# A change to a kernel

A Trainium2 kernel in Tile. Each change is traced through the code before it is run; then its result is given, and at the end why.

## The inputs

From the reference program:

~~~python
D_MODEL = 1024
BATCH = 1
SEQ = 1024
DEPTH = 1
EXPAND = 2
D_MIX = EXPAND * D_MODEL
D_SSD = D_MIX // 2
D_MLA = D_MIX - D_SSD
SSD_HEAD_DIM = 64
SSD_HEADS = D_SSD // SSD_HEAD_DIM
SSD_GROUPS = 2
SSD_HPG = SSD_HEADS // SSD_GROUPS
SSD_STATE = 128
CONV_WIDTH = 4
CHUNK = 128
MLA_HEADS = 8
QK_NOPE = 64
QK_ROPE = 32
QK_DIM = QK_NOPE + QK_ROPE
V_HEAD = D_MLA // MLA_HEADS
Q_LORA = 384
KV_LORA = 256
ROPE_THETA = 10000.0
Q_BLOCK = 128
D_FF = 2816
N_MOD = 9
EPS = 1e-6
D_CONV = D_SSD + 2 * SSD_GROUPS * SSD_STATE
IN_WIDTHS = (D_SSD, D_SSD, SSD_GROUPS * SSD_STATE, SSD_GROUPS * SSD_STATE,
             SSD_HEADS, Q_LORA, KV_LORA, QK_ROPE)
D_IN_PROJ = sum(IN_WIDTHS)
IN_SPLITS = tuple(int(v) for v in np.cumsum(IN_WIDTHS)[:-1])
kernel_name = "hymba_ssd_mla_macaron_adaln"
~~~

The reference program's inputs, by name, type and shape:

~~~text
x: float32 [1, 1024, 1024]
c: float32 [1, 1024]
positions: int32 [1, 1024]
w_ada: float32 [1, 1024, 9216]
b_ada: float32 [1, 9216]
norm_ffn1: float32 [1, 1024]
ffn1_w_gate: float32 [1, 1024, 2816]
ffn1_w_up: float32 [1, 1024, 2816]
ffn1_w_down: float32 [1, 2816, 1024]
norm_mix: float32 [1, 1024]
w_in: float32 [1, 1024, 3248]
conv_w: float32 [1, 4, 1536]
conv_b: float32 [1, 1536]
dt_bias: float32 [1, 16]
a_log: float32 [1, 16]
d_skip: float32 [1, 16]
ssd_norm_w: float32 [1, 1024]
q_norm_w: float32 [1, 384]
w_uq: float32 [1, 384, 768]
kv_norm_w: float32 [1, 256]
w_ukv: float32 [1, 256, 1536]
mla_norm_w: float32 [1, 1024]
w_out: float32 [1, 2048, 1024]
norm_ffn2: float32 [1, 1024]
ffn2_w_gate: float32 [1, 1024, 2816]
ffn2_w_up: float32 [1, 1024, 2816]
ffn2_w_down: float32 [1, 2816, 1024]
norm_final: float32 [1024]
~~~

## The kernel

This version passes the check below. Parts that the changes do not touch are left out, as marked.

~~~python
import itertools
import math
from contextlib import ExitStack, nullcontext
import numpy as np
import concourse.bass as bass
import concourse.tile as tile
from concourse import bacc, mybir
from concourse.bass_utils import run_bass_kernel_spmd
F32 = mybir.dt.float32
F32R = mybir.dt.float32r
I32 = mybir.dt.int32
AF = mybir.ActivationFunctionType
ALU = mybir.AluOpType
AX = mybir.AxisListType
PSUM = bass.MemoryType.PSUM
DRAM = bass.MemoryType.DRAM
P = 128
S = 1024
D = 1024
KT = 8
NF = 22
EPS = 1e-6
V_BADA = 0
# ... lines 24 to 26 left out
V_NF = 96
V_CW = 104
V_CB = 152
V_SSDN = 164
V_MLAN = 172
V_QN = 180
V_KVN = 183
V_D = 185
V_DTB = 193
V_ALOG = 194
V_C = 210
NV = 218
C_ID = 0
C_TRI = 128
C_FAR = 256
C_FREQ = 384
C_SEL = 385
NCONST = 401
NFILL = [3] * 8 + [2] * 8
NSIDE = [0, 0, 3, 3, 3, 3, 3, 2]
WOP = 4
NOUT = 4
NWAIT = (2, 3)
SP1 = ()
ACT0 = (3, 6)
LWAIT = 2
SCALED = ((0, 2), (6,))
LATE = 1
NORM1 = (0, 0, 2, 2, 1, 1)
WPOOL = (12, 13)
SPREAD = ((1, 3, 5, 7), ())
TWO_PI = 2.0 * math.pi
def _pieces(v, bits, n=3):
    out = []
    r = v
    for i in range(n - 1):
        if r == 0.0:
            out.append(0.0)
            continue
        e = math.floor(math.log2(abs(r)))
        g = 2.0 ** (e - bits + 1)
        p = round(r / g) * g
        out.append(float(p))
        r = r - p
    out.append(float(np.float32(r)))
    return out
def _wrapped(n):
    from decimal import Decimal, getcontext
    getcontext().prec = 60
    pi = Decimal("3.14159265358979323846264338327950288419716939937510582097494")
    two = 2 * pi
    r = Decimal(n) % two
    if r > pi:
        r -= two
    return r
def _dec_pieces(r, bits, n=3):
    from decimal import Decimal
    out = []
    for i in range(n - 1):
        f = float(r)
        if f == 0.0:
            out.append(0.0)
            continue
        e = math.floor(math.log2(abs(f)))
        g = 2.0 ** (e - bits + 1)
        p = round(f / g) * g
        out.append(float(p))
        r = r - Decimal(p)
    out.append(float(np.float32(float(r))))
    return out
def _two_pi_pieces():
    from decimal import Decimal
    return _dec_pieces(2 * Decimal("3.14159265358979323846264338327950288419716939937510582097494"), 12)
class Layer:
    def __init__(self, ctx, tc, io):
        self.ctx, self.tc, self.nc, self.io = ctx, tc, tc.nc, io
        nc = self.nc
        pool = lambda name, bufs, **k: ctx.enter_context(tc.tile_pool(name=name, bufs=bufs, **k))
# ... lines 105 to 113 left out
        self.kc = self.const.tile([P, NCONST], F32, name="kc")
        self.kv = self.const.tile([P, NV], F32, name="kv")
        nc.sync.dma_start(out=self.kv, in_=io["vecs"])
        nc.sync.dma_start(out=self.kc, in_=io["consts"])
        self.ident = self.kc[:, C_ID:C_ID + P]
        self.ones_r = self.const.tile([P, P], F32R, name="ones_r")
        nc.scalar.activation(out=self.ones_r, in_=self.ident, func=AF.Copy, scale=0.0, bias=1.0)
        self.ones = self.ones_r.bitcast(F32)
        self.mod = self.const.tile([P, 72], F32, name="mod")
        self.scl = self.const.tile([P, 24], F32, name="scl")
        self.gat = self.const.tile([P, 24], F32, name="gat")
    def open_weights(self, nraw, nsplit, size):
        if self.wctx is not None:
            self.wctx.close()
        self.wctx = ExitStack()
        self.ctx.push(self.wctx)
        self.wts = self.wctx.enter_context(self.tc.tile_pool(name="wts", bufs=1, side="right", reuse_waits="tile"))
        self.wraw, self.wsplit, self.wsize = nraw, nsplit, size
    def raw(self, src, shape):
        n = int(np.prod(shape))
        t = self.wts.tile([P, self.wsize], F32, name="raw", bufs=self.wraw)[:, :n]
        v = t if len(shape) == 1 else t.rearrange("p (a b) -> p a b", b=shape[1])
        self.nc.sync.dma_start(out=v, in_=src)
        return v
    def split(self, src, shape):
        return self.parts(self.raw(src, shape), shape)
    def parts(self, r, shape, engine=None):
        nc = self.nc
        n = int(np.prod(shape))
        hi = self.wts.tile([P, self.wsize], F32R, name="whi", bufs=self.wsplit)[:, :n]
        lo = self.wts.tile([P, self.wsize], F32R, name="wlo", bufs=self.wsplit)[:, :n]
        if len(shape) > 1:
            hi = hi.rearrange("p (a b) -> p a b", b=shape[1])
            lo = lo.rearrange("p (a b) -> p a b", b=shape[1])
        self.made = nc.scalar.copy(out=hi, in_=r)
        (engine or nc.vector).tensor_tensor(out=lo, in0=r, in1=hi.bitcast(F32), op=ALU.subtract)
        return hi, lo
    def mm3(self, out, lhs, rhs, first=True, last=True):
        nc = self.nc
        n = len(lhs)
        for i in range(n):
            (ah, al), (bh, bl) = lhs[i], rhs[i]
            nc.tensor.matmul(out=out, lhsT=ah, rhs=bh, start=first and i == 0, stop=False)
            nc.tensor.matmul(out=out, lhsT=ah, rhs=bl, start=False, stop=False)
            nc.tensor.matmul(out=out, lhsT=al, rhs=bh, start=False, stop=last and i == n - 1)
    def mm_k(self, out, w, h, ks):
        self.mm3(out, [self.krows(w)[k] for k in ks], [self.krows(h)[k] for k in ks], first=ks[0] == 0, last=ks[-1] == KT - 1)
    def pair(self, wg, wu, t):
        return self.split(wg[t], (8, P)), self.split(wu[t], (8, P))
    def dn(self):
        return self.dnp.tile([P, 512], F32, name="dn")
    def mm(self):
        return self.mmp.tile([P, 2, 512], F32, name="mm")
    def ada_finish(self, m, col, n, acc):
        ps = self.dn()
        for t in range(n):
            self.nc.tensor.matmul(out=ps[:, t:t + 1], lhsT=acc[:, t * P:(t + 1) * P], rhs=self.ones[:, 0:1], start=True, stop=True)
        self.ada_use(m, col, n, ps)
    def ada_use(self, m, col, n, ps):
        nc = self.nc
        mv = self.mod[:, m * 8 + col:m * 8 + col + n]
        nc.vector.tensor_tensor(out=mv, in0=ps[:, 0:n], in1=self.kv[:, V_BADA + m * 8 + col:V_BADA + m * 8 + col + n], op=ALU.add)
        b, kind = divmod(m, 3)
        cc = 8 * b + col
        if kind == 1:
            w = self.kv[:, V_N1 + cc:V_N1 + cc + n]
            nc.vector.scalar_tensor_tensor(out=self.scl[:, cc:cc + n], in0=mv, scalar=1.0, in1=w, op0=ALU.add, op1=ALU.mult)
        elif kind == 2:
            nc.vector.tensor_scalar(out=self.gat[:, cc:cc + n], in0=mv, scalar1=1.0 if b == 1 else 0.5, scalar2=None, op0=ALU.mult)
    def ada_add(self, acc, r, j):
        engine = self.nc.vector
        cj = self.cact[:, j:j + 1]
        if j == 0:
            engine.tensor_scalar(out=acc, in0=r, scalar1=cj, scalar2=None, op0=ALU.mult)
        else:
            engine.scalar_tensor_tensor(out=acc, in0=r, scalar=cj, in1=acc, op0=ALU.mult, op1=ALU.add)
    def ada_half(self, m, half, tp):
        src = self.io["w_ada"].rearrange("(p j) n -> p j n", j=8)
        acc = tp.tile([P, 512], F32, name="acc", bufs=1)
        for jj in range(4):
            n0 = m * 1024 + half * 512
            r = self.raw(src[:, 2 * jj:2 * jj + 2, n0:n0 + 512], (2, 512))
            for k in range(2):
                self.ada_add(acc, r[:, k], 2 * jj + k)
            yield
        self.ada_finish(m, half * 4, 4, acc)
        yield
    def ada_vec(self, m, tp):
        for half in range(2):
            yield from self.ada_half(m, half, tp)
    def rms(self, parts, n, tp, out, w=512, summed=False, slow=False):
        nc = self.nc
        nt = w // P
        acc = parts[0] if summed else None
        for x in () if summed else parts:
            sq = self.tmp.tile([P, 512], F32, name="t")[:, 0:w]
            self.squared = nc.scalar.activation(out=sq, in_=x, func=AF.Square)
            if acc is None:
                acc = sq
            else:
                nc.vector.tensor_tensor(out=acc, in0=acc, in1=sq, op=ALU.add)
            if slow:
                yield
        yield
        if not slow:
            yield
        ps = self.dn()
        for t in range(nt):
            nc.tensor.matmul(out=ps[:, 0:nt], lhsT=acc[:, t * P:(t + 1) * P], rhs=self.kc[:, C_SEL + 4 * t:C_SEL + 4 * t + nt],
                             start=t == 0, stop=t == nt - 1)
        r = self.rsqrt(ps[:, 0:nt], n, nt)
        yield
        yield
        dg = self.diagonals(r, nt)
        yield
        out.append(self.across(dg, w))
        yield
    def diagonals(self, r, nt):
        nc = self.nc
        rh = self.const.tile([P, 8], F32R, name="rh", bufs=2)[:, 0:nt]
        rl = self.const.tile([P, 8], F32, name="rl", bufs=2)[:, 0:nt]
        nc.vector.tensor_copy(out=rh, in_=r)
        nc.vector.tensor_tensor(out=rl, in0=r, in1=rh.bitcast(F32), op=ALU.subtract)
        out = []
        for x in (rh.bitcast(F32), rl):
            d = self.tmp.tile([P, 512], F32R, name="t")[:, 0:nt * P]
            self.spread = nc.vector.tensor_tensor(out=d.rearrange("p (t l) -> p t l", l=P), in0=self.ident.unsqueeze(1).broadcast_to([P, nt, P]),
                                                  in1=x.unsqueeze(2).broadcast_to([P, nt, P]), op=ALU.mult)
            out.append(d)
        return out
    def across(self, dg, w):
        pb = self.dn()[:, 0:w]
        for i, d in enumerate(dg):
            self.nc.tensor.matmul(out=pb, lhsT=self.ones_r, rhs=d, start=i == 0, stop=i == 1)
        rb = self.tmp.tile([P, 512], F32, name="rs", bufs=2)[:, 0:w]
        self.nc.scalar.copy(out=rb, in_=pb)
        return rb
    def rsqrt(self, total, n, nt):
        nc = self.nc
        new = lambda: self.const.tile([P, 8], F32, name="sm", bufs=8)[:, 0:nt]
        ms = new()
        nc.vector.tensor_scalar(out=ms, in0=total, scalar1=1.0 / n, scalar2=EPS, op0=ALU.mult, op1=ALU.add)
        y = new()
        nc.vector.tensor_scalar(out=y.bitcast(I32), in0=ms.bitcast(I32), scalar1=-0.5, scalar2=1597463007.0, op0=ALU.mult, op1=ALU.add)
        for _ in range(3):
            t = new()
            nc.vector.tensor_tensor(out=t, in0=y, in1=y, op=ALU.mult)
            nc.vector.scalar_tensor_tensor(out=t, in0=t, scalar=-0.5, in1=ms, op0=ALU.mult, op1=ALU.mult)
            y2 = new()
            nc.vector.scalar_tensor_tensor(out=y2, in0=t, scalar=1.5, in1=y, op0=ALU.add, op1=ALU.mult)
            y = y2
        return y
    def norm_split(self, x, r, scale, shift, hi, lo, tp, engine=None):
        nc = self.nc
        t = self.tmp.tile([P, 512], F32, name="t")
# ... lines 269 to 278 left out
    def ada_norm(self, xT, b, hh, hT, tp, spread=(), order=None, make=None):
        out = []
        yield from self.rms([self.cols(xT, j, hh * 512, 512) for j in order or range(KT)], D, tp, out, slow=order is not None)
        if make is not None:
            hT.append(make())
        for j in range(KT):
            self.ada_tile(xT, b, hh, j, out[0], hT, tp, self.nc.gpsimd if j in spread else None)
            if j % 2:
                yield
    def ada_tile(self, xT, b, hh, j, r, hT, tp, engine=None):
        return self.norm_split(self.cols(xT, j, hh * 512, 512), r, self.scl[:, 8 * b + j:8 * b + j + 1],
                        self.mod[:, 24 * b + j:24 * b + j + 1], hT[hh][0][:, j], hT[hh][1][:, j], tp, engine)
    def big(self, hh):
        hi = self.main.tile([P, KT, 512], F32R, name=f"bh{hh}")
        lo = self.main.tile([P, KT, 512], F32R, name=f"bl{hh}")
        return hi, lo
    def krows(self, pair, c=slice(None)):
        return [(pair[0][:, k, c], pair[1][:, k, c]) for k in range(pair[0].shape[1])]
    def cols(self, xT, j, c0, n):
        if isinstance(xT, list):
            return xT[c0 // 512][:, j, c0 % 512:c0 % 512 + n]
        return xT[:, j, c0:c0 + n]
    def ffn(self, xT, hT, wg, wu, wd, b, tp, side, begin, mid, quarters, ws):
        nc = self.nc
        acts = {}
        def load(t):
            ws[t] = self.pair(wg, wu, t)
        def gateup_mm(ps, t, hh, i, ks=range(KT)):
            self.mm_k(ps[i], ws[t][i], hT[hh], ks)
        def act(ps, t, hh):
            s = self.tmp.tile([P, 512], F32, name="t")
            nc.scalar.activation(out=s, in_=ps[0], func=AF.Silu)
            a = self.tmp.tile([P, 512], F32, name="t")
            nc.vector.tensor_tensor(out=a, in0=s, in1=ps[1], op=ALU.mult)
            ah = tp.tile([P, 512], F32R, name="ah", bufs=6)
            al = tp.tile([P, 512], F32R, name="al", bufs=6)
            nc.scalar.copy(out=ah, in_=a)
            nc.vector.tensor_tensor(out=al, in0=a, in1=ah.bitcast(F32), op=ALU.subtract)
            acts[(t, hh)] = (ah, al)
        def gateup(t, hh):
            ps = [None]
            def g():
                m = self.mm()
                ps[0] = [m[:, 0], m[:, 1]]
                gateup_mm(ps[0], t, hh, 0)
            def u():
                gateup_mm(ps[0], t, hh, 1)
                act(ps[0], t, hh)
            return [g, u]
        def down_weights(i):
            return [self.split_down(wd[(2 * i + k) * P:(2 * i + k + 1) * P, :], tp) for k in range(2)]
        def down(i, hh, w, n=512):
            def unit(o, q):
                f = slice(o * P, (o + 1) * P)
                x = self.cols(xT, o, hh * 512 + q * n, n)
                a = slice(q * n, q * n + n)
                ps = self.dn()
                self.mm3(ps[:, 0:n], [(w[k][0][:, f], w[k][1][:, f]) for k in range(2)],
                         [[t[:, a] for t in acts[(2 * i + k, hh)]] for k in range(2)])
                nc.vector.scalar_tensor_tensor(out=x, in0=ps[:, 0:n], scalar=self.gat[:, 8 * b + o:8 * b + o + 1],
                                               in1=x, op0=ALU.mult, op1=ALU.add)
            def two(o, q):
                return lambda: (unit(o, q), unit(o + 1, q))
# ... lines 342 to 380 left out
    def weave(self, units, gens=(), drain=False):
        for u in units:
            u()
            for g in gens:
                if g is not None:
                    next(g, None)
        if drain:
            for g in gens:
                if g is not None:
                    for _ in g:
                        pass
    def paced(self, gen, steps):
        for n in steps:
            for _ in range(n):
                next(gen, None)
            yield
        yield from gen
    def split_down(self, src, tp):
        nc = self.nc
        r = self.raw(src, (1024,))
        hi = tp.tile([P, 1024], F32R, name="dhi", bufs=2)
        lo = tp.tile([P, 1024], F32R, name="dlo", bufs=2)
        nc.scalar.copy(out=hi, in_=r)
        nc.vector.tensor_tensor(out=lo, in0=r, in1=hi.bitcast(F32), op=ALU.subtract)
        return hi, lo
    def rope_tables(self, rp):
        nc, tc = self.nc, self.tc
        scratch = self.dram.tile([3, 8, 16, P], F32, name="cs_d")
        self.cs_d = scratch
        pos = rp.tile([P, P], I32, name="pos", bufs=1)
# ... lines 411 to 414 left out
        def new(name="rp", bufs=4):
            return rp.tile([P, P], F32, name=name, bufs=bufs)
        def ts(i, s1, o1, s2=None, o2=None, o=None):
            o = new() if o is None else o
            if o2 is None:
                nc.vector.tensor_scalar(out=o, in0=i, scalar1=s1, scalar2=None, op0=o1)
            else:
                nc.vector.tensor_scalar(out=o, in0=i, scalar1=s1, scalar2=s2, op0=o1, op1=o2)
            return o
        def fma(i, s, j, o=None):
            o = new() if o is None else o
            nc.vector.scalar_tensor_tensor(out=o, in0=i, scalar=float(s), in1=j, op0=ALU.mult, op1=ALU.add)
            return o
        def rnd(i, unit):
            m = 1.5 * 2.0 ** 23 * unit
            return ts(ts(i, m, ALU.add), -m, ALU.add)
        def mulround(i, s):
            return rnd(ts(i, float(s), ALU.mult), 1.0)
        tp_ = _two_pi_pieces()
        posf = new()
        nc.vector.tensor_copy(out=posf, in_=pos)
        ang = ts(posf, self.kc[:, C_FREQ:C_FREQ + 1], ALU.mult)
        ah = rnd(ang, 4096.0)
        r = fma(ah, -1.0, ang, o=new("rr", 1))
# ... lines 439 to 443 left out
        def wrap(r):
            n = mulround(r, 1.0 / TWO_PI)
            for pc in tp_:
                fma(n, -pc, r, o=r)
# ... lines 448 to 464 left out
        sn = new()
        nc.scalar.activation(out=sn, in_=r, func=AF.Sin)
        nc.gpsimd.dma_start(out=scratch[2].rearrange("b i l -> (b i) l"), in_=sn)
        ns = ts(sn, -1.0, ALU.mult)
        nc.gpsimd.dma_start(out=scratch[1].rearrange("b i l -> (b i) l"), in_=ns)
        ab = ts(r, -1.0, ALU.mult)
        nc.vector.tensor_tensor(out=ab, in0=r, in1=ab, op=ALU.max)
        ts(ab, -1.0, ALU.mult, math.pi / 2, ALU.add, o=ab)
        cn = new()
        nc.scalar.activation(out=cn, in_=ab, func=AF.Sin)
        nc.gpsimd.dma_start(out=scratch[0].rearrange("b i l -> (b i) l"), in_=cn)
        yield
    def load_rope(self, t, row, engine=None):
        for k, i in enumerate((0, 0, 1, 2)):
            r0 = row + 16 * k
            (engine or self.nc.gpsimd).dma_start(out=t[r0:r0 + 16, :].rearrange("i (b l) -> i b l", l=P),
                                     in_=self.cs_d[i].rearrange("b i l -> i b l"))
    def run(self):
        nc, tc, io = self.nc, self.tc, self.io
        xT = self.main.tile([P, KT, S], F32, name="x32")
        self.cact = self.const.tile([P, 8], F32, name="cact")
        nc.scalar.activation(out=self.cact, in_=self.kv[:, V_C:V_C + 8], func=AF.Silu)
        x_d = self.dram.tile([P, KT, S], F32, name="x_d")
        self.x_d = x_d
        ws = {}
        hT = [self.big(0)]
        with tc.tile_pool(name="start", bufs=2, reuse_waits="tile") as st:
            p0, r1 = self.startup(xT, hT, st, ws)
        hT.append(self.big(1))
        with tc.tile_pool(name="ffn1", bufs=5, reuse_waits="tile") as tp:
            self.hT = []
            self.ffn(xT, hT, io["wg1"], io["wu1"], io["wd1"], 0, tp, self.side_work(tp),
                     self.first_tiles(xT, hT, tp, p0, r1), self.to_mixer(xT, 0, tp), None, ws)
            last = self.to_mixer(xT, 1, tp)
            next(last)
        xT = self.mixer(last)
        with tc.tile_pool(name="ffn2", bufs=5, reuse_waits="tile") as tp:
            hT = self.hT
            sq = []
            def quarters(c0):
                if not sq:
                    sq.append(self.main.tile([P, KT, S], F32, name="x32"))
                return self.finish_quarter(xT, c0, sq[0][:, :, c0 - 512:c0 - 256], SCALED[c0 // 256 - 2])
            self.ffn(xT, hT, io["wg2"], io["wu2"], io["wd2"], 2, tp, None,
                     self.first_tiles2(xT, hT, tp), self.finish(xT, 0, 512, tp),
                     quarters, {})
    def side_work(self, tp):
        yield from self.ada_vec(2, tp)
        yield from self.rope_tables(tp)
        for m in (4, 3, 5, 7, 6, 8):
            yield from self.ada_vec(m, tp)
    def startup(self, xT, hT, st, ws):
        nc, io = self.nc, self.io
        src = io["w_ada"].rearrange("(p j) n -> p j n", j=8)
        raws, accs = {}, {}
        def load(q):
            raws[q] = st.tile([P, 2, 8, 256], F32, name="ada0") if q < 2 else self.main.tile([P, 2, 8, 256], F32, name=("bh1", "bl1")[q - 2])
            for m in range(2):
                nc.sync.dma_start(out=raws[q][:, m], in_=src[:, :, m * 1024 + q * 256:m * 1024 + q * 256 + 256])
        def scale_chain(q):
            accs[q] = st.tile([P, 2, 256], F32, name="acc", bufs=2)
            for j in range(8):
                c, r, acc = self.cact[:, j:j + 1], raws[q][:, 1, j], accs[q][:, j % 2]
                if j < 2:
                    nc.vector.tensor_scalar(out=acc, in0=r, scalar1=c, scalar2=None, op0=ALU.mult)
                else:
                    nc.vector.scalar_tensor_tensor(out=acc, in0=r, scalar=c, in1=acc, op0=ALU.mult, op1=ALU.add)
            nc.vector.tensor_tensor(out=accs[q][:, 0], in0=accs[q][:, 0], in1=accs[q][:, 1], op=ALU.add)
        def shift_products(q, g):
            for j in range(4 * g, 4 * g + 4):
                r = raws[q][:, 0, j]
                nc.scalar.activation(out=r, in_=r, func=AF.Copy, scale=self.cact[:, j:j + 1])
        def shift_sums(q, a, b, n=2):
            r = raws[q][:, 0]
            nc.gpsimd.tensor_tensor(out=r[:, a:a + n], in0=r[:, a:a + n], in1=r[:, b:b + n], op=ALU.add)
        def shift(q):
            for g in range(2):
                shift_products(q, g)
                shift_sums(q, 4 * g, 4 * g + 2)
            shift_sums(q, 0, 4)
            shift_sums(q, 0, 1, 1)
        def finish(q):
            for m, acc in ((1, accs[q][:, 0]), (0, raws[q][:, 0, 0])):
                self.ada_finish(m, q * 2, 2, acc)
        def shift_mm(q):
            ps = self.dn()
            for t in range(2):
                for j in range(8):
                    nc.tensor.matmul(out=ps[:, t:t + 1], lhsT=raws[q][:, 0, j, t * P:(t + 1) * P], rhs=self.cact[:, j:j + 1],
                                     start=j == 0, stop=j == 7)
            return ps
        def features(q):
            ts = []
            for j in (2 * q, 2 * q + 1):
                t = self.tmp.tile([P, 512], F32, name="t")
                nc.vector.scalar_tensor_tensor(out=t, in0=xT[:, j, 0:512], scalar=self.scl[:, j:j + 1], in1=r0[0], op0=ALU.mult, op1=ALU.mult)
                nc.scalar.activation(out=hT[0][0][:, j], in_=t, func=AF.Identity, bias=self.mod[:, j:j + 1])
                ts.append((j, t))
            def rest():
                for j, t in ts:
                    nc.vector.scalar_tensor_tensor(out=hT[0][1][:, j], in0=t, scalar=self.mod[:, j:j + 1], in1=hT[0][0][:, j].bitcast(F32),
                                                   op0=ALU.add, op1=ALU.subtract)
            return rest
        for k in range(0, KT, 2):
            nc.sync.dma_start(out=xT[:, k:k + 2, 0:512], in_=io["xT"][:, k:k + 2, 0:512])
        load(0)
        ws[0] = [self.raw(io[n][0], (8, P)) for n in ("wg1", "wu1")]
        ws[1] = [self.raw(io[n][1], (8, P)) for n in ("wg1", "wu1")]
        for q in range(1, 4):
            load(q)
        for k in range(0, KT, 2):
            nc.sync.dma_start(out=xT[:, k:k + 2, 512:1024], in_=io["xT"][:, k:k + 2, 512:1024])
        r0, r1 = [], []
        p = [self.mm(), self.mm()]
        def products(q, t):
            for i in range(2):
                self.mm_k(p[t][:, i], ws[t][i], hT[0], (2 * q, 2 * q + 1))
        def split(t, i):
            ws[t][i] = self.parts(ws[t][i], (8, P), nc.gpsimd)
        with self.tc.manual_schedule(engines={nc.vector.engine, nc.gpsimd.engine, nc.scalar.engine, nc.tensor.engine}):
            n0 = self.rms([xT[:, j, 0:512] for j in range(KT)], D, st, r0)
            for _ in range(3):
                next(n0)
            ps = shift_mm(0)
            split(0, 0)
            for _ in range(3):
                next(n0)
            split(0, 1)
            scale_chain(0)
            self.ada_use(0, 0, 2, ps)
            self.ada_finish(1, 0, 2, accs[0][:, 0])
            for q in range(4):
                rest = features(q)
                if q == 0:
                    split(1, 0)
                    split(1, 1)
                if q < 3:
                    shift(q + 1)
                    scale_chain(q + 1)
                rest()
                if q == 3:
                    n1 = self.rms([xT[:, j, 512:1024] for j in range(KT)], D, st, r1)
                    next(n1)
                products(q, 0)
                if q < 3:
                    finish(q + 1)
                    products(q, 1)
        for i in range(2):
            self.mm_k(p[1][:, i], ws[1][i], hT[0], (6, 7))
            next(n1, None)
        for _ in n1:
            pass
        return p, r1
    def first_tiles(self, xT, hT, tp, p0, r1):
        nc = self.nc
        def go(load, gateup_mm, act, gateup):
            for j in range(KT):
                last = self.ada_tile(xT, 0, 1, j, r1[0], hT, tp, nc.gpsimd if j in SP1 else None)
                if j in ACT0:
                    t = ACT0.index(j)
                    act([p0[t][:, 0], p0[t][:, 1]], t, 0)
            p = [[self.dn(), self.dn()] for _ in range(2)]
            for k in range(0, KT, 2):
                for t in range(2):
                    for i in range(2):
                        gateup_mm(p[t], t, 1, i, (k, k + 1))
            for t in range(2):
                act(p[t], t, 1)
            return last.ins
        return go
    def first_tiles2(self, xT, hT, tp):
        def go(load, gateup_mm, act, gateup):
            load(0)
            load(1)
            self.weave(gateup(0, 0) + gateup(1, 0), [self.norm1, self.norm1], drain=True)
            self.weave(gateup(0, 1) + gateup(1, 1))
        return go
    def to_mixer(self, xT, hh, tp):
        c = slice(hh * 512, hh * 512 + 512)
        self.nc.gpsimd.dma_start(out=self.x_d[:, :, c], in_=xT[:, :, c])
        self.hT.append(self.big(hh))
        yield from self.ada_norm(xT, 1, hh, self.hT, tp, spread=SPREAD[hh])
    def write(self, xT, c0, w, r, scaled=(), behind=None):
        nc = self.nc
        for j in sorted(range(0, KT, 2), key=lambda j: behind is not None and j not in scaled):
            while behind is not None and j not in scaled and behind not in self.tailed:
                yield
            after = self.tailed.get(behind)
            with self.tc.issue_after(after) if after is not None and j not in scaled else nullcontext():
                for i in (j, j + 1):
                    x = self.cols(xT, i, c0, w)
                    if j in scaled:
                        nc.gpsimd.tensor_tensor(out=x, in0=x, in1=r, op=ALU.mult)
                    else:
                        nc.vector.scalar_tensor_tensor(out=x, in0=x, scalar=self.kv[:, V_NF + i:V_NF + i + 1], in1=r, op0=ALU.mult, op1=ALU.mult)
            x = xT[c0 // 512][:, j:j + 2, c0 % 512:c0 % 512 + w]
            (nc.scalar if j in scaled else nc.sync).dma_start(out=self.io["out"][:, j:j + 2, c0:c0 + w], in_=x)
            yield
    def finish(self, xT, c0, w, tp):
        r = []
        yield from self.rms([self.cols(xT, j, c0, w) for j in range(KT)], D, tp, r, w=w)
        yield from self.write(xT, c0, w, r[0])
    def finish_quarter(self, xT, c0, sq, scaled):
        nc = self.nc
        ps = self.mm()[:, 0, 0:2]
        def sums(js):
            for j in js:
                for t in range(2):
                    nc.tensor.matmul(out=ps, lhsT=sq[:, j, t * P:(t + 1) * P], rhs=self.kc[:, C_SEL + 4 * t:C_SEL + 4 * t + 2],
                                     start=j == 0 and t == 0, stop=j == KT - 1 and t == 1)
        for j in range(0, KT, 2):
            for i in (j, j + 1):
                nc.scalar.activation(out=sq[:, i], in_=self.cols(xT, i, c0, 256), func=AF.Square)
            if j:
                sums((j - 2, j - 1))
            yield
        sums((KT - 2, KT - 1))
        for j in scaled:
            for i in (j, j + 1):
                x = self.cols(xT, i, c0, 256)
                nc.scalar.activation(out=x, in_=x, func=AF.Copy, scale=self.kv[:, V_NF + i:V_NF + i + 1])
        r = self.rsqrt(ps, D, 2)
        yield
        yield
        yield
        dg = self.diagonals(r, 2)
        self.tailed[c0] = self.spread.ins
        rb = self.across(dg, 256)
        yield
        yield from self.write(xT, c0, 256, rb, scaled, c0 + 256 if c0 + 256 < S else None)
    def mixer(self, norm_h1):
        nc, tc, io = self.nc, self.tc, self.io
        hT, x_d = self.hT, self.x_d
        win = io["win"]
        z_d = self.dram.tile([KT, P, S], F32, name="z_d")
        cl_d = self.dram.tile([5, P, S], F32, name="cl_d")
        kr_d = self.dram.tile([32, S], F32, name="kr_d")
        ac_d = self.dram.tile([8, 16, P], F32, name="ac_d")
        ea_d = self.dram.tile([8, 16, P], F32, name="ea_d")
        x2_d = self.dram.tile([P, KT, S], F32, name="x2_d")
        kv, kc = self.kv, self.kc
        self.open_weights(3, 3, 1024)
        xs = self.main.tile([P, KT, S], F32, name="x32")
        halves = [slice(0, 512), slice(512, 1024)]
        def proj(i):
            w = self.split(win[i], (8, P))
            ps = self.mm()
            for hh in range(2):
                self.mm3(ps[:, hh], self.krows(w), self.krows(hT[hh]))
            return ps
        sm_ctx = ExitStack()
        sm = sm_ctx.enter_context(tc.tile_pool(name="ssd_small", bufs=1, reuse_waits="tile"))
        BT = sm.tile([P, 2, S], F32, name="BT")
        CT = sm.tile([P, 2, S], F32, name="CT")
        def gate(ps, j, hh, sp):
            st = sp.tile([P, 512], F32, name="st", bufs=3)
            nc.scalar.activation(out=st, in_=ps, func=AF.Silu)
            nc.scalar.dma_start(out=z_d[j, :, halves[hh]], in_=st)
        with tc.tile_pool(name="conv", bufs=2, reuse_waits="tile") as cp:
            cs = cp.tile([P, S], F32, name="cs", bufs=1)
            self.load_rope(cs, 64, nc.sync)
            kr = cp.tile([32, S], F32, name="kr", bufs=1)
            dtr = cp.tile([16, S], F32, name="dtr", bufs=1)
            rw = [self.raw(win[i], (8, P)) for i in (12, 13, 14)]
            ws = [self.parts(rw[i], (8, P), nc.gpsimd if i + 12 in WPOOL else None) for i in range(2)]
            for hh in range(2):
                c = halves[hh]
                pss = [None] * 3
                def unit(i, hh=hh, pss=pss):
                    def go():
                        pss[i] = self.dn()
                        if i == 2 and hh == 0:
                            with tc.issue_after(self.squared.ins) if LATE else nullcontext():
                                ws.append(self.parts(rw[2], (8, P), nc.gpsimd if 14 in WPOOL else None))
                        self.mm3(pss[i], self.krows(ws[i])[0:4], self.krows(hT[hh])[0:4], last=False)
                    def go2():
                        self.mm3(pss[i], self.krows(ws[i])[4:8], self.krows(hT[hh])[4:8], first=False)
                    return [go, go2]
                self.weave(unit(0) + unit(1) + unit(2), [self.paced(norm_h1, NORM1)] if hh == 0 else [], drain=True)
                ps, z0, z1 = pss
                nc.scalar.activation(out=dtr[:, c], in_=ps[0:16], func=AF.Identity, bias=kv[0:16, V_DTB:V_DTB + 1])
                t1 = cp.tile([32, 512], F32, name="t1", bufs=1)
                t2 = cp.tile([32, 512], F32, name="t2", bufs=1)
# ... lines 748 to 754 left out
            def conv(i, dst):
                ps = proj(i).rearrange("p a b -> p (a b)")
                a = cp.tile([P, S], F32, name="cva")
                w = lambda tap: kv[:, V_CW + tap * 12 + i:V_CW + tap * 12 + i + 1]
                nc.scalar.activation(out=a, in_=ps, func=AF.Identity, scale=w(3), bias=kv[:, V_CB + i:V_CB + i + 1])
                for d in range(1, 4):
                    nc.vector.scalar_tensor_tensor(out=a[:, d:S], in0=ps[:, 0:S - d], scalar=w(3 - d), in1=a[:, d:S],
                                                   op0=ALU.mult, op1=ALU.add)
                nc.scalar.activation(out=dst, in_=a, func=AF.Silu)
# ... lines 764 to 769 left out
        with tc.tile_pool(name="ssd", bufs=4, reuse_waits="tile") as sp:
            state = sp.tile([P, 2, 512], F32, name="state", bufs=1)
            yT = [None, None]
            rr = {}
            def post(hh):
# ... lines 775 to 777 left out
                def sums(g):
                    for t in range(4):
                        nc.tensor.matmul(out=ps[:, 4 * g:4 * g + 4], lhsT=accs[g][:, t * P:(t + 1) * P], rhs=kc[:, C_SEL + 4 * t:C_SEL + 4 * t + 4],
                                         start=t == 0, stop=t == 3)
                for j in range(KT):
# ... lines 783 to 785 left out
                    zt = sp.tile([P, 512], F32, name="st", bufs=3)
# ... lines 787 to 789 left out
                    if j % 4 == 0:
                        accs.append(sp.tile([P, 512], F32, name="sq", bufs=2))
                        nc.scalar.activation(out=accs[-1], in_=x, func=AF.Square)
                    else:
                        sq = self.tmp.tile([P, 512], F32, name="t")
# ... lines 795 to 809 left out
            def split_y(hh):
                yT[hh] = self.big(hh)
                for j in range(KT):
                    self.norm_split(xs[:, j, halves[hh]], rr[(hh, j // 4)][0], kv[:, V_SSDN + j:V_SSDN + j + 1], None,
                                    yT[hh][0][:, j], yT[hh][1][:, j], sp)
                    if j % 2:
                        yield
            def z_units(i):
                cur = {}
                def go(hh, q):
                    if hh == 0 and q == 0:
                        cur["w"], cur["ps"] = self.split(win[i], (8, P)), self.mm()
                    ks = slice(4 * q, 4 * q + 4)
                    self.mm3(cur["ps"][:, hh], self.krows(cur["w"])[ks], self.krows(hT[hh])[ks], first=q == 0, last=q == 1)
                    if q == 1:
                        gate(cur["ps"][:, hh], i - 13, hh, sp)
                return [lambda hh=hh, q=q: go(hh, q) for hh in range(2) for q in range(2)]
            def latent_units(hh):
                cur = {}
                def go(i, q):
                    if q == 0:
                        cur["w"] = self.split(win[21 + i], (8, P))
                        if i % 2 == 0:
                            cur["ps"] = self.mm()
                    ks = slice(4 * q, 4 * q + 4)
                    ps = cur["ps"][:, i % 2]
                    self.mm3(ps, self.krows(cur["w"])[ks], self.krows(hT[hh])[ks], first=q == 0, last=q == 1)
                    if q == 1:
                        st = sp.tile([P, 512], F32, name="st", bufs=3)
                        nc.scalar.copy(out=st, in_=ps)
                        nc.scalar.dma_start(out=cl_d[i, :, halves[hh]], in_=st)
                return [lambda i=i, q=q: go(i, q) for i in range(5) for q in range(2)]
            def out_units(get, os, hh, pool, name, **kw):
                cur = {}
                def a(o):
                    w = get(o)
                    cur[o] = self.dn()
                    self.mm3(cur[o], self.krows(w)[0:4], self.krows(yT[hh])[0:4], last=False)
                def b(o):
                    ps = cur[o]
                    self.mm3(ps, self.krows(get(o))[4:8], self.krows(yT[hh])[4:8], first=False)
                    xt = pool.tile([P, 512], F32, name=name, **kw)
                    nc.sync.dma_start(out=xt, in_=x_d[:, o, halves[hh]])
                    nc.vector.scalar_tensor_tensor(out=xt, in0=ps, scalar=self.gat[:, 8 + o:9 + o], in1=xt, op0=ALU.mult, op1=ALU.add)
                    nc.gpsimd.dma_start(out=x2_d[:, o, halves[hh]], in_=xt)
# ... lines 855 to 882 left out
            def get(o):
                if o not in ws:
                    ws[o] = self.parts(self.raw(io["wo"][o], (8, P)), (8, P), nc.gpsimd if len(ws) < WOP else None)
                return ws[o]
# ... lines 887 to 889 left out
        ms = ml_ctx.enter_context(tc.tile_pool(name="mla_s", bufs=1, reuse_waits="tile"))
        asum = [ms.tile([P, 512], F32, name=f"asum{hh}") for hh in range(2)]
        la_ctx = ExitStack()
        la = la_ctx.enter_context(tc.tile_pool(name="latent", bufs=4, reuse_waits="tile"))
        with tc.tile_pool(name="wo1", bufs=4, side="right", reuse_waits="tile") as op:
# ... lines 895 to 902 left out
        y = [self.main.tile([P, KT, 512], F32, name=n) for n in ("bh1", "bl1")]
        rs = [[], []]
        yT = [None, None]
        def split_y2(hh, js, after=None):
            for j in js:
                with tc.issue_after(after) if after is not None else nullcontext():
                    nc.scalar.copy(out=yT[hh][0][:, j], in_=y[hh][:, j])
                nc.vector.tensor_tensor(out=yT[hh][1][:, j], in0=y[hh][:, j], in1=yT[hh][0][:, j].bitcast(F32), op=ALU.subtract)
                if j % 2:
                    yield
        def scales(hh):
            yield from self.rms([asum[hh]], 1024, None, rs[hh], summed=True)
        def wide():
            t = self.main.tile([P, KT, S], F32R, name="x32")
            return t[:, :, 0:512], t[:, :, 512:1024]
        sc = scales(0)
        first = {}
        def after(n):
# ... lines 921 to 926 left out
            if n == 28:
                first["ps"] = self.mm()
                first[0] = [self.split(io["wo"][8][:, 4 * q:4 * q + 4], (4, P)) for q in range(2)]
                t = ms.tile([P, 2, S], F32R, name="kvlo")
# ... lines 931 to 937 left out
        def first_unit(o, q):
            self.mm3(first["ps"][:, o], self.krows(first[o][q]), self.krows(yT[0])[4 * q:4 * q + 4], first=q == 0, last=q == 1)
        def extra(n):
            step = lambda: next(sc)
            unit = lambda o, q: lambda: first_unit(o, q)
            if n == 30:
                return [step, step, unit(0, 0), step]
            if n == 31:
                return [unit(0, 1), step, unit(1, 0), step, unit(1, 1)]
            return []
        with tc.tile_pool(name="attn", bufs=1, reuse_waits="tile") as ap:
            self.attention(ap, cq, ck, kr_d, y, asum, after, extra)
            xT = [self.main.tile([P, KT, 512], F32, name="bh1"), None]
        self.open_weights(4, 4, 1024)
        with tc.tile_pool(name="wo2", bufs=4, reuse_waits="tile") as op:
# ... lines 953 to 962 left out
            def evac(o, hh, ps):
                t = self.tmp.tile([P, 512], F32, name="t")
                nc.vector.scalar_tensor_tensor(out=t, in0=ps, scalar=self.gat[:, 8 + o:9 + o], in1=rs[hh][0], op0=ALU.mult, op1=ALU.mult)
                nc.vector.tensor_tensor(out=xT[hh][:, o], in0=xT[hh][:, o], in1=t, op=ALU.add)
            def out_units2(os, hh):
                cur = {}
                def go(o, q):
                    if o not in ws:
                        ws[o] = self.split(io["wo"][8 + o], (8, P))
                    if q == 0:
                        cur[o] = self.dn()
                    ks = slice(4 * q, 4 * q + 4)
                    self.mm3(cur[o], self.krows(ws[o])[ks], self.krows(yT[hh])[ks], first=q == 0, last=q == 1)
                    if q == 1:
                        evac(o, hh, cur[o])
                return [lambda o=o, q=q: go(o, q) for o in os for q in range(2)]
            def second():
                yield from split_y2(1, range(KT), made)
                xT[1] = self.main.tile([P, KT, 512], F32, name="bl1")
                for o in range(0, KT, 2):
                    nc.sync.dma_start(out=xT[1][:, o:o + 2], in_=x2_d[:, o:o + 2, halves[1]])
                yield from scales(1)
# ... lines 985 to 995 left out
            self.weave(out_units2((6, 7), 0), [itertools.islice(n1, 4)])
            def squares():
                while True:
                    yield
                    yield next(n1)
# ... lines 1001 to 1006 left out
    def chain(self, *gens):
        for g in gens:
            yield from g
    def ssd_scalars(self, dtr, sm, cp, ac_d, ea_d):
        nc, kv = self.nc, self.kv
        ps = self.dn()
# ... lines 1013 to 1015 left out
        def new(pool=cp, name=None):
            k[0] += 1
            return pool.tile([P, P], F32, name=name or f"sc{k[0]}", bufs=1)
# ... lines 1019 to 1026 left out
        A = cp.tile([P, 16], F32, name="A", bufs=1)
# ... lines 1028 to 1048 left out
        ps = self.dn()
# ... lines 1050 to 1069 left out
    def ssd_stages(self, xs, BT, CT, state, ac_d, ea_d, sp):
        nc, kv, kc = self.nc, self.kv, self.kc
        hb = lambda t, c, g: t[:, c, 8 * g:8 * g + 8].unsqueeze(2).broadcast_to([P, 8, 64])
        chunk, group = {}, {}
        def ahead(c, g):
            l = slice(c * P, (c + 1) * P)
            M = sp.tile([P, 8, P], F32, name="M", bufs=2)
            nc.sync.dma_start(out=M, in_=ac_d[c:c + 1, 8 * g:8 * g + 8, :].broadcast_to([P, 8, P]))
            if g == 0:
# ... lines 1079 to 1083 left out
                cbm = sp.tile([P, 2, P], F32, name="cbm", bufs=2)
                nc.vector.tensor_tensor(out=cbm, in0=pcb[:, 0:256].rearrange("p (g l) -> p g l", l=P),
                                        in1=kc[:, C_TRI:C_TRI + P].unsqueeze(1).broadcast_to([P, 2, P]), op=ALU.mult)
                bt = sp.tile([P, 2, P], F32, name="bt", bufs=2)
                nc.scalar.copy(out=bt, in_=pcb[:, 256:512].rearrange("p (g l) -> p g l", l=P))
                ea = sp.tile([P, 8, P], F32, name="ea", bufs=1)
# ... lines 1090 to 1101 left out
            xdt = sp.tile([P, 8, 64], F32, name="xdt", bufs=2)
            nc.vector.tensor_tensor(out=xdt, in0=pxt.rearrange("p (h q) -> p h q", q=64), in1=hb(self.dt, c, g), op=ALU.mult)
            xdd = sp.tile([P, 8, 64], F32, name="xdd", bufs=2)
# ... lines 1105 to 1107 left out
        def scan(c, g):
# ... lines 1109 to 1114 left out
            if c > 0:
# ... lines 1116 to 1118 left out
                yo = self.tmp.tile([P, 512], F32, name="t").rearrange("p (j l) -> p j l", l=P)
# ... lines 1120 to 1136 left out
    def latents(self, ms, la, cl_d):
        nc, kv = self.nc, self.kv
        halves = [slice(0, 512), slice(512, 1024)]
        ch = self.main.tile([P, KT, S], F32R, name="x32")
        kvlo = ms.tile([P, 2, S], F32R, name="kvlo")
        cq = (ch[:, 0:3], ch[:, 3:6])
        ck = (ch[:, 6:8], kvlo)
        def work():
            for dst, base, n, wcol in ((ck, 3, 2, V_KVN), (cq, 0, 3, V_QN)):
                parts, accs = [], []
                for hh in range(2):
                    for j in range(n):
                        t = la.tile([P, 512], F32, name="cl", bufs=6)
                        nc.sync.dma_start(out=t, in_=cl_d[base + j, :, halves[hh]])
                        parts.append(t)
                        sq = la.tile([P, 512], F32, name="acc", bufs=2) if j == 0 else self.tmp.tile([P, 512], F32, name="t")
# ... lines 1153 to 1176 left out
    def values(self, ck, vb, V):
        nc = self.nc
        n = min(512, self.wsize // 2)
        for c0 in range(0, 512, n):
            c = slice(c0, c0 + n)
            w = self.split(self.io["wv"][vb][:, :, c], (2, n))
            for tt in range(8):
                ps = self.dn()
                self.mm3(ps[:, 0:n], self.krows(ck, slice(tt * P, (tt + 1) * P)), self.krows(w))
                nc.scalar.copy(out=V[0][:, tt, c], in_=ps[:, 0:n])
                nc.vector.tensor_tensor(out=V[1][:, tt, c], in0=ps[:, 0:n], in1=V[0][:, tt, c].bitcast(F32), op=ALU.subtract)
            yield
    def attention(self, ap, cq, ck, kr_d, y, asum, after, extra):
        nc, io, kv, kc = self.nc, self.io, self.kv, self.kc
        halves = [slice(0, 512), slice(512, 1024)]
        scale = 1.0 / math.sqrt(96.0)
        for i in range(4):
            ap.tile([P, (i + 1) * 256], F32, name=f"p{i}", bufs=2)
        for x in ("th", "tl"):
            ap.tile([P, 2, 256], F32R, name=x, bufs=2)
        ap.tile([P, 4], F32, name="sts", bufs=8)
        Kb = [[ap.tile([P, S], F32R, name=f"K{i}{x}") for x in "hl"] for i in range(2)]
        cs = [ap.tile([P, S], F32, name=f"cs{i}") for i in range(2)]
        for i in range(2):
            rows = slice(64 - 64 * i, 128 - 64 * i)
            kf = ap.tile([P, S], F32, name="p3", bufs=2)
# ... lines 1203 to 1209 left out
        mask = ap.tile([P, S], F32, name="mask")
        nc.gpsimd.memset(mask[:, 0:S - P], 0.0)
        nc.vector.tensor_copy(out=mask[:, S - P:S], in_=kc[:, C_FAR:C_FAR + P])
        def keys(hp):
            w = self.split(io["wk"][hp], (2, P))
            for hh in range(2):
                c = halves[hh]
                ps = self.dn()
                self.mm3(ps, self.krows(w), self.krows(ck, c))
                for i in range(2):
                    rows = slice(64 * i, 64 * i + 64)
                    nc.scalar.copy(out=Kb[i][0][rows, c], in_=ps[rows])
                    nc.vector.tensor_tensor(out=Kb[i][1][rows, c], in0=ps[rows], in1=Kb[i][0][rows, c].bitcast(F32), op=ALU.subtract)
        def queries(h):
            w = self.split(io["wq"][h], (3, P))
            out = []
            for hh in range(2):
# ... lines 1227 to 1229 left out
                qf = self.tmp.tile([P, 512], F32, name="t")
                nc.vector.scalar_tensor_tensor(out=qf, in0=ps, scalar=-scale, in1=cs[h % 2][:, c], op0=ALU.mult, op1=ALU.mult)
                qh = ap.tile([P, 512], F32R, name="qh", bufs=3)
                ql = ap.tile([P, 512], F32R, name="ql", bufs=3)
# ... lines 1234 to 1237 left out
        def scores(h, qb, q):
# ... lines 1239 to 1248 left out
            st = ap.tile([P, 4], F32, name="sts", bufs=8)
            p = ap.tile([P, (qb // 2 + 1) * 256], F32, name=f"p{qb // 2}", bufs=2)
# ... lines 1251 to 1258 left out
        def flush():
            for p, st in late:
                nc.vector.reciprocal(out=st[:, 2:3], in_=st[:, 1:2])
                nc.vector.tensor_scalar(out=p, in0=p, scalar1=st[:, 2:3], scalar2=None, op0=ALU.mult)
            late.clear()
        def turn(Pt, k2):
# ... lines 1265 to 1269 left out
            th = ap.tile([P, 2, 256], F32R, name="th", bufs=2)
            tl = ap.tile([P, 2, 256], F32R, name="tl", bufs=2)
# ... lines 1272 to 1276 left out
        def mix(h, qp, Pt, V, between):
# ... lines 1278 to 1297 left out
            else:
                sq = self.tmp.tile([P, 512], F32, name="t")[:, 0:256]
# ... lines 1300 to 1305 left out
        def units(n):
            if n >= len(items):
                return []
            h, qp = items[n]
            out = []
            if qp == 2 and h < 7:
                out.append(lambda: q.__setitem__(h + 1, queries(h + 1)))
            if qp == 0 and h % 2 == 0 and h > 0:
                out.append(lambda: keys(h // 2))
            Pts[n] = []
            out += [lambda qb=qb: Pts[n].append(scores(h, qb, q[h])) for qb in (2 * qp, 2 * qp + 1)]
            return out
        V = self.big(0)
# ... lines 1319 to 1325 left out
        for n, (h, qp) in enumerate(items):
            if h == 4 and qp == 0:
                V = self.big(0)
# ... lines 1329 to 1332 left out
def _layouts(i):
# ... lines 1334 to 1362 left out
    parts = [col(f("b_ada")), col(f("norm_ffn1")), col(f("norm_mix")), col(f("norm_ffn2")), col(i["norm_final"]),
             col(f("conv_w")), col(f("conv_b")), col(f("ssd_norm_w")), col(f("mla_norm_w")), col(f("q_norm_w")),
             col(f("kv_norm_w")), dskip, dtb, np.tile(f("a_log")[None], (P, 1)), np.asarray(i["c"])[0].reshape(P, 8)]
    out["vecs"] = np.concatenate(parts, 1)
    kc = np.zeros((P, NCONST), np.float32)
# ... lines 1368 to 1370 left out
    kc[:, C_FREQ] = np.tile((10000.0 ** (-np.arange(0, 32, 2) / 32.0)).astype(np.float32), 8)
# ... lines 1372 to 1375 left out
def kernel(**inputs):
# ... lines 1377 to 1379 left out
    for k, v in arrays.items():
        io[k] = nc.dram_tensor(k, v.shape, mybir.dt.from_np(v.dtype), kind="ExternalInput").ap()
    io["out"] = nc.dram_tensor("out", (P, KT, S), F32, kind="ExternalOutput").ap()
# ... lines 1383 to 1389 left out
~~~

## The check

Each version is built for the chip and then run in the instruction-level simulator with its race detector on. The run must end, and the outputs must be finite and agree with the reference within bounds. A version can fail by a data race, a semaphore race, a deadlock, NaN or inf, wrong values, a read of memory that it has not written, or a refusal by the build. The simulator fills memory that was never written with NaN and refuses most reads of bytes that still belong to an earlier tile. Tile gives a tile its slot at its first write; tiles of one tag take their slots in the order in which the code first writes them, while other ready work may be reordered; a deadlock over slots is found when the kernel is built.

## Change 1, to the kernel above

~~~diff
--- before.py
+++ after.py
@@ -50,6 +50,9 @@
 SP1 = ()
 ACT0 = (3, 6)
 LWAIT = 2
+NADD = 5
+NSUM = 1
+TIS = ((0, 0), (0, 1), (1, 0), (1, 1))
 SCALED = ((0, 2), (6,))
 LATE = 1
 NORM1 = (0, 0, 2, 2, 1, 1)
@@ -552,7 +555,7 @@
                 for j in range(8):
                     nc.tensor.matmul(out=ps[:, t:t + 1], lhsT=raws[q][:, 0, j, t * P:(t + 1) * P], rhs=self.cact[:, j:j + 1],
                                      start=j == 0, stop=j == 7)
-            return ps
+                yield ps
         def features(q):
             ts = []
             for j in (2 * q, 2 * q + 1):
@@ -576,44 +579,64 @@
             nc.sync.dma_start(out=xT[:, k:k + 2, 512:1024], in_=io["xT"][:, k:k + 2, 512:1024])
         r0, r1 = [], []
         p = [self.mm(), self.mm()]
-        def products(q, t):
-            for i in range(2):
-                self.mm_k(p[t][:, i], ws[t][i], hT[0], (2 * q, 2 * q + 1))
+        def products(q, part, tis=TIS):
+            for t, i in tis:
+                for k in (2 * q, 2 * q + 1):
+                    for w in ws[t][i] if part == 0 else ws[t][i][:1]:
+                        nc.tensor.matmul(out=p[t][:, i], lhsT=w[:, k], rhs=hT[0][part][:, k], start=k == 0 and part == 0 and w is ws[t][i][0],
+                                         stop=k == 7 and part == 1)
         def split(t, i):
             ws[t][i] = self.parts(ws[t][i], (8, P), nc.gpsimd)
+        def squares(sq, js):
+            for j in js:
+                nc.scalar.activation(out=sq[:, j], in_=xT[:, j, 512:1024], func=AF.Square)
         with self.tc.manual_schedule(engines={nc.vector.engine, nc.gpsimd.engine, nc.scalar.engine, nc.tensor.engine}):
             n0 = self.rms([xT[:, j, 0:512] for j in range(KT)], D, st, r0)
             for _ in range(3):
                 next(n0)
-            ps = shift_mm(0)
+            sh = shift_mm(0)
+            next(sh)
             split(0, 0)
             for _ in range(3):
                 next(n0)
-            split(0, 1)
+            for t, i in ((0, 1), (1, 0), (1, 1)):
+                split(t, i)
+            ps = next(sh)
             scale_chain(0)
+            self.ada_finish(1, 0, 2, accs[0][:, 0])
             self.ada_use(0, 0, 2, ps)
-            self.ada_finish(1, 0, 2, accs[0][:, 0])
             for q in range(4):
                 rest = features(q)
                 if q == 0:
-                    split(1, 0)
-                    split(1, 1)
+                    rest()
+                    shift(1)
+                    shift(2)
+                if q == 1:
+                    shift(3)
+                    sq = raws[0].rearrange("p m j n -> p (m j n)").rearrange("p (j n) -> p j n", n=512)
+                if q == 2:
+                    squares(sq, range(8))
+                    for j in range(1, NADD):
+                        nc.gpsimd.tensor_tensor(out=sq[:, 0], in0=sq[:, 0], in1=sq[:, j], op=ALU.add)
+                if q == 3:
+                    for j in range(NADD + 1, 8):
+                        nc.vector.tensor_tensor(out=sq[:, NADD], in0=sq[:, NADD], in1=sq[:, j], op=ALU.add)
                 if q < 3:
-                    shift(q + 1)
                     scale_chain(q + 1)
-                rest()
-                if q == 3:
-                    n1 = self.rms([xT[:, j, 512:1024] for j in range(KT)], D, st, r1)
-                    next(n1)
-                products(q, 0)
+                if q > 0:
+                    rest()
+                products(q, 0, TIS[:NSUM] if q == 3 else TIS)
                 if q < 3:
                     finish(q + 1)
                     products(q, 1)
-        for i in range(2):
-            self.mm_k(p[1][:, i], ws[1][i], hT[0], (6, 7))
-            next(n1, None)
-        for _ in n1:
-            pass
+            ps = self.dn()
+            for j in (0, NADD):
+                for t in range(4):
+                    nc.tensor.matmul(out=ps[:, 0:4], lhsT=sq[:, j, t * P:(t + 1) * P], rhs=self.kc[:, C_SEL + 4 * t:C_SEL + 4 * t + 4],
+                                     start=j == 0 and t == 0, stop=j > 0 and t == 3)
+            products(3, 0, TIS[NSUM:])
+            products(3, 1)
+            r1.append(self.across(self.diagonals(self.rsqrt(ps[:, 0:4], D, 4), 4), 512))
         return p, r1
     def first_tiles(self, xT, hT, tp, p0, r1):
         nc = self.nc
~~~

### Trace

1. The diff, hunk by hunk.
   - Constants NADD=5, NSUM=1 and TIS (four (t, i) pairs) are new.
   - `shift_mm` becomes a generator with `yield ps` once per t. It touches one "dn" PSUM tile.
   - `products(q, part, tis)` issues raw matmuls into `p[t][:, i]`. `squares` writes eight [P, 512] squares.
   - In the schedule, all splits move ahead of `scale_chain(0)`, `ada_finish(1)` goes ahead of `ada_use(0)`, and the `shift` calls come earlier. `raws[0]` becomes `sq`, and gpsimd and vector fold it.
   - The tail replaces the `n1` generator with explicit matmuls, `rsqrt`, `diagonals` and `across`, now inside `manual_schedule`.

2. `shift_mm` by hand. The first `next(sh)` runs `ps = self.dn()` and eight matmuls for t=0 into column 0, with start at j=0 and stop at j=7, and yields. The second does column 1 and yields the same `ps`. Could column 1's start harm column 0? The Trainium skill's PSUM page says a `first_mm` clears has_written bits over the bank, not data. Group 0 has ended by then, so its sum stays. `ada_use(0, 0, 2, ps)` follows the second `next`, so both columns are written before they are read.

3. "dn" slots. The writes go in this order: the rms sum (#1), the shift sum (#2), the broadcast of `r0` (#3), then `ada_finish(1)` (#4). Only then does `ada_use(0)` read #2. If #4 had to wait for #2 while the vector queue stands at #4's reader, that would be a deadlock. The pool's bufs line is left out. However, `p = [[self.dn(), self.dn()] for _ in range(2)]` in `first_tiles` writes all four tiles in an interleaved loop before any `act`, so at least four slots exist. Tile #5 (`finish(1)`) needs at most #1's slot, whose last reader is `rsqrt`, traced long before. No cycle arises.

4. `n0` count. After three `next` calls the generator stands just after `rsqrt`. The fourth passes the second yield, the fifth makes the diagonals, and the sixth runs `out.append(self.across(dg, w))`. So `r0[0]` exists before `features(0)`.

5. Splits. `for t, i in ((0, 1), (1, 0), (1, 1)): split(t, i)` keeps the order 00, 01, 10, 11. Each does a scalar copy to `whi` and a gpsimd subtract to `wlo`, as before. The raw DMAs are traced earlier, so their loads depend on nothing later. Four whi/wlo pairs were live in the old code up to the last products too, so the demand is unchanged.

6. Ada order by q. Iteration 0 runs shift(1), shift(2), scale_chain(1) and finish(1). Iteration 1 runs shift(3), scale_chain(2) and finish(2). Iteration 2 runs scale_chain(3) and finish(3). `features(1)` reads `scl[:, 2:4]` and `mod[:, 2:4]`, written by finish(1). `features(3)` reads columns 6 and 7, written by finish(3). Each `raws[q][:, 0, 0]` is complete through `shift_sums(q, 0, 1, 1)` before its finish. `accs` has two slots: accs[2] takes accs[0]'s, whose reader `ada_finish(1, 0, 2, ...)` came earlier.

7. `raws[0]` as `sq`. The tile [P, 2, 8, 256] holds 4096 floats per partition, exactly 8 x 512, and the two rearranges merge the contiguous dims and split them into 8 x 512. Is anything of `raws[0]` still needed? `[:, 1]` is read by `scale_chain(0)` and `[:, 0]` by `shift_mm(0)`, both before the loop. `finish` is called only for q+1, that is 1 to 3. So `squares(sq, range(8))` at q=2 overwrites dead data, and the tracked WAR edges point to earlier vector and PE work. "ada0" gets only two tiles (q<2), so no later tile claims the slot inside the pool.

8. The source of the squares is `xT[:, j, 512:1024]`, filled by sync DMAs traced before the block. Those DMAs follow load(1) to load(3), which go into fresh slots, so the scalar queue's wait ends.

9. The folds. Gpsimd runs j=1..4 into `sq[:, 0]`: 0+1+2+3+4. Vector at q=3 runs range(6, 8) into `sq[:, 5]`: 5+6+7. All eight are counted once. All operands are SBUF F32, so gpsimd touches no PSUM. The regions are disjoint.

10. Tail sum. For j in (0, 5) and t in 0..3, the rhs is `C_SEL + 4 * t` with four columns, ending at 401 = NCONST. Start comes only at j=0, t=0 and stop only at j=5, t=3, so one group accumulates over a whole [P, 4] output. That is the same form as `rms` with nt=4, scaled by D=1024. `rsqrt` takes eight "sm" tiles; its first user's tiles have had all their readers, `diagonals` included. `across(..., 512)` takes the second "rs" slot. `r1` gets one entry, which `first_tiles` reads as `r1[0]`.

11. Products. Part 0 multiplies hi and lo weights by `hT[0][0]`, and part 1 multiplies hi weights by `hT[0][1]`. These are the three terms of `mm3`. Start is true at k=0, part 0 and `w is ws[t][i][0]`; the tuple yields the same object, so it is true exactly once per bank. Are all k covered? For q=0..2 both parts run for all four pairs. At q=3, part 0 runs for TIS[:1] in the loop and TIS[1:] after it, then `products(3, 1)` runs for all four. Stop falls at k=7 part 1, the last matmul of each bank. Each `p[t][:, i]` is 512 fp32, one bank, so four open groups never share a bank with each other or with a "dn" tile. Operands are F32R on both sides.

12. Features and lo halves. At q=0 `rest()` is called at once; for q>0 it is called before `products(q, 0)`, so `hT[0][1]` is written before part 1 reads it. Between `features(q)` and its `rest()` no other "t" tile is taken, which asks less of that tag than the old code, where `n1` could take more. The tail's `diagonals` takes two after every `rest`.

13. Removed `n1`. It also set `self.squared`, but `to_mixer`'s rms sets it again before the mixer uses it. The old trailing `mm_k` for p[1] is replaced by step 11.

14. Manual order. Inside the block each value is produced by a line traced before its consumer, on every engine named. Step 3's slot question was the only backward edge, and it closed. What `manual_schedule` does beyond keeping order is not printed.

15. Weighing: no fault was found. The riskiest new access is `sq` over `raws[0]`; it is closed by `if q < 3: finish(q + 1)`, which never returns to tile 0. Next is the reordered `ada_finish(1)`, closed by the four live "dn" tiles in `first_tiles`. The forecast is a pass.

Verdict before the run: it passes the check (chance of passing: 88 in 100).

### Result

The version passed the check.

## Why change 1 passed

A near version read memory that it had not written, or went out of bounds:

~~~text
RuntimeError: Attempt to read data for sbuf tensor ada0_327 (id: 59) accessed memory that's potentially conflicting with
  - ada0_97 (line 523, 
~~~

From that version to this one (the hunks that bear on the fault; one other is left out):

~~~diff
--- before.py
+++ after.py
@@ -51,6 +51,7 @@
 ACT0 = (3, 6)
 LWAIT = 2
-EARLY = 4
-NADD = 6
+NADD = 5
+NSUM = 1
+TIS = ((0, 0), (0, 1), (1, 0), (1, 1))
 SCALED = ((0, 2), (6,))
 LATE = 1
@@ -591,7 +591,4 @@
             for j in js:
                 nc.scalar.activation(out=sq[:, j], in_=xT[:, j, 512:1024], func=AF.Square)
-        def square_sums(sq, js):
-            for j in js:
-                nc.gpsimd.tensor_tensor(out=sq[:, 0], in0=sq[:, 0], in1=sq[:, j], op=ALU.add)
         with self.tc.manual_schedule(engines={nc.vector.engine, nc.gpsimd.engine, nc.scalar.engine, nc.tensor.engine}):
             n0 = self.rms([xT[:, j, 0:512] for j in range(KT)], D, st, r0)
@@ -617,23 +614,27 @@
                 if q == 1:
                     shift(3)
-                    sq = st.tile([P, 2, 8, 256], F32, name="ada0").rearrange("p m j n -> p (m j n)").rearrange("p (j n) -> p j n", n=512)
-                    squares(sq, range(8) if EARLY == 8 else range(EARLY))
-                    square_sums(sq, range(1, NADD))
+                    sq = raws[0].rearrange("p m j n -> p (m j n)").rearrange("p (j n) -> p j n", n=512)
                 if q == 2:
-                    squares(sq, range(EARLY, 8))
+                    squares(sq, range(8))
+                    for j in range(1, NADD):
+                        nc.gpsimd.tensor_tensor(out=sq[:, 0], in0=sq[:, 0], in1=sq[:, j], op=ALU.add)
+                if q == 3:
+                    for j in range(NADD + 1, 8):
+                        nc.vector.tensor_tensor(out=sq[:, NADD], in0=sq[:, NADD], in1=sq[:, j], op=ALU.add)
                 if q < 3:
                     scale_chain(q + 1)
                 if q > 0:
                     rest()
-                products(q, 0)
+                products(q, 0, TIS[:NSUM] if q == 3 else TIS)
                 if q < 3:
                     finish(q + 1)
-                products(q, 1)
+                    products(q, 1)
             ps = self.dn()
-            js = [0] + list(range(NADD, 8))
-            for j in js:
+            for j in (0, NADD):
                 for t in range(4):
                     nc.tensor.matmul(out=ps[:, 0:4], lhsT=sq[:, j, t * P:(t + 1) * P], rhs=self.kc[:, C_SEL + 4 * t:C_SEL + 4 * t + 4],
-                                     start=j == 0 and t == 0, stop=j == js[-1] and t == 3)
+                                     start=j == 0 and t == 0, stop=j > 0 and t == 3)
+            products(3, 0, TIS[NSUM:])
+            products(3, 1)
             r1.append(self.across(self.diagonals(self.rsqrt(ps[:, 0:4], D, 4), 4), 512))
         return p, r1
~~~

The easiest place to break is the reuse of `raws[0]` as eight squares: every `sq[:, j]` must be written before a fold reads it, and only after the old contents are dead. At q=2 `squares(sq, range(8))` writes all eight, and only then does `for j in range(1, NADD)` with NADD=5 read 0 to 4. At q=3 the vector loop reads 5, 6 and 7. The old contents were last read by `shift_mm(0)` and `scale_chain(0)`, before the loop.

The near version took a third "ada0" tile from a pool with `bufs=2`. At q=1 it ran `squares` over `range(EARLY)`, that is 0 to 3, then `square_sums(sq, range(1, NADD))` with NADD=6, which reads 1 to 5. Squares 4 and 5 were written only at q=2 by `squares(sq, range(EARLY, 8))`. The reads of `sq[:, 4]` and `sq[:, 5]` thus met bytes still holding an earlier tile. The message names the tensors `ada0_327` and `ada0_97`; that the latter is the first "ada0" load is likely, as the text is cut off.

The rule comes from the check: most reads of bytes that still belong to an earlier tile are refused. With the same early fold on the `raws[0]` alias, stale values would likely be summed instead (not run).

On a chip. No chip run of this version is shown, and a pass in the simulator leaves that open.

The trace in hindsight. The forecast was right. Steps 7 and 9 decided it: eight squares over dead `raws[0]`, each counted once. Neither states outright that all eight precede the fold, the point the near version broke; step 14 covers it only in general words.

Step 12's "asks less of that tag than the old code, where `n1` could take more" is false of the span from `features` to `rest`: the old loop also called `rest()` before creating `n1`, so no other "t" tile came between them there either. Over the whole of `startup` it is true, since the `rms` behind `n1` took eight "t" tiles for its squares, which are now in `sq`.

Step 3's "at least four slots exist" is a guess, since the "dn" pool's bufs line is left out and the loop in `first_tiles` may be reordered. The pass settles that no slot deadlock occurs in the build.

To carry over. When a reduction is split over loop trips and its scratch reuses an old tile's memory, list which slices are written by the trip in which each fold first reads them, using the real constants.
